# Hand-synchronised whole-network kernel for two layers: conformer convolution, stick-breaking attention and PEER expert lookup

A Trainium2 kernel in raw Bass, reviewed for correctness before it was run.

## The reference

~~~python
import math
import jax, jax.numpy as jnp
from jax import lax
import numpy as np
D_MODEL = 2048
BATCH = 1
SEQ = 256
DEPTH = 2
CHUNK = 64
N_A = DEPTH // 2
N_B = DEPTH - N_A
CONV_WIDTH = 31
SB_HEADS = 16
SB_HEAD_DIM = D_MODEL // SB_HEADS
Q_BLOCK = 128
PEER_HEADS = 8
N_KEYS = 128
N_EXPERTS = N_KEYS * N_KEYS
PEER_TOPK = 16
D_QUERY = 256
D_QHALF = D_QUERY // 2
TOKEN_BLOCK = 128
ALPHA = (2.0 * DEPTH) ** 0.25
DEEPNORM_BETA = (8.0 * DEPTH) ** -0.25
LN_EPS = 1e-5
kernel_name = "yoco_conformer_stickbreaking_peer"
def layer_norm(x, g, b):
    xf = x.astype(jnp.float32)
    mu = jnp.mean(xf, axis=-1, keepdims=True)
    var = jnp.mean(jnp.square(xf - mu), axis=-1, keepdims=True)
    y = (xf - mu) * lax.rsqrt(var + LN_EPS)
    return (y * g + b).astype(x.dtype)
def conformer_conv(x, w_in, b_in, w_dw, b_dw, ln_g, ln_b, w_out, b_out):
    h = x @ w_in + b_in
    a, gate = jnp.split(h, 2, axis=-1)
    h = a * jax.nn.sigmoid(gate)
    h = lax.conv_general_dilated(
        h, w_dw.astype(h.dtype), window_strides=(1,), padding=[(CONV_WIDTH - 1, 0)],
        dimension_numbers=("NWC", "WIO", "NWC"), feature_group_count=D_MODEL) + b_dw
    h = layer_norm(h, ln_g, ln_b)
    h = jax.nn.swish(h)
    return h @ w_out + b_out
def split_heads(t):
    b, s, _ = t.shape
    return t.reshape(b, s, SB_HEADS, SB_HEAD_DIM).transpose(0, 2, 1, 3)
def stick_breaking_attention(q, k, v):
    seq = q.shape[2]
    scale = SB_HEAD_DIM ** -0.5
    outs = []
    for blk in range(seq // Q_BLOCK):
        t0, t1 = blk * Q_BLOCK, (blk + 1) * Q_BLOCK
        qb = q[:, :, t0:t1]
        kb = k[:, :, :t1]
        vb = v[:, :, :t1]
        z = jnp.einsum("bhtd,bhsd->bhts", qb, kb,
                       preferred_element_type=jnp.float32) * scale
        t_idx = t0 + jnp.arange(Q_BLOCK)[:, None]
        s_idx = jnp.arange(t1)[None, :]
        mask = s_idx < t_idx
        log_one_minus = jnp.where(mask, jax.nn.log_sigmoid(-z), 0.0)
        log_rest = lax.cumsum(log_one_minus, axis=3, reverse=True) - log_one_minus
        att = jnp.where(mask, jnp.exp(jax.nn.log_sigmoid(z) + log_rest), 0.0)
        outs.append(jnp.einsum("bhts,bhsd->bhtd", att.astype(vb.dtype), vb))
    return jnp.concatenate(outs, axis=2)
def peer(x, w_q, sub_keys, u_tab, v_tab):
    b, s, d = x.shape
    n_tok = b * s
    xt = x.reshape(n_tok, d)
    q = (xt @ w_q).reshape(n_tok, PEER_HEADS, 2, D_QHALF)
    sc = jnp.einsum("thcd,hckd->thck", q, sub_keys,
                    preferred_element_type=jnp.float32)
    top_s, top_i = lax.top_k(sc, PEER_TOPK)
    cand_s = (top_s[:, :, 0, :, None] + top_s[:, :, 1, None, :]).reshape(
        n_tok, PEER_HEADS, PEER_TOPK * PEER_TOPK)
    cand_e = (top_i[:, :, 0, :, None] * N_KEYS + top_i[:, :, 1, None, :]).reshape(
        n_tok, PEER_HEADS, PEER_TOPK * PEER_TOPK)
    best_s, best_j = lax.top_k(cand_s, PEER_TOPK)
    experts = jnp.take_along_axis(cand_e, best_j, axis=-1)
    gates = jax.nn.softmax(best_s, axis=-1).astype(x.dtype)
    n_blk = n_tok // TOKEN_BLOCK
    def block_fn(args):
        xb, eb, gb = args
        u = u_tab[eb]
        h = jnp.einsum("thkd,td->thk", u, xb)
        coef = gb * jax.nn.gelu(h, approximate=False)
        return jnp.einsum("thk,thkd->td", coef, v_tab[eb])
    out = lax.map(block_fn, (xt.reshape(n_blk, TOKEN_BLOCK, d),
                             experts.reshape(n_blk, TOKEN_BLOCK, PEER_HEADS, PEER_TOPK),
                             gates.reshape(n_blk, TOKEN_BLOCK, PEER_HEADS, PEER_TOPK)))
    return out.reshape(b, s, d)
def setup_inputs(seed: int = 0) -> dict:
    key = jax.random.key(seed)
    ks = jax.random.split(key, 20)
    D = D_MODEL
    f32 = jnp.float32
    nrm = lambda k, shape, scale: jax.random.normal(k, shape, f32) * scale
    return {
        "x": jax.random.normal(ks[0], (BATCH, SEQ, D), f32),
        "conv_w_in": nrm(ks[1], (N_A, D, 2 * D), D ** -0.5),
        "conv_b_in": nrm(ks[2], (N_A, 2 * D), 0.02),
        "conv_w_dw": nrm(ks[3], (N_A, CONV_WIDTH, 1, D), CONV_WIDTH ** -0.5),
        "conv_b_dw": nrm(ks[4], (N_A, D), 0.02),
        "conv_ln_g": 1.0 + nrm(ks[5], (N_A, D), 0.02),
        "conv_ln_b": nrm(ks[6], (N_A, D), 0.02),
        "conv_w_out": nrm(ks[7], (N_A, D, D), D ** -0.5 * DEEPNORM_BETA),
        "conv_b_out": nrm(ks[8], (N_A, D), 0.02),
        "attn_w_kv": jnp.concatenate([
            nrm(ks[9], (D, D), D ** -0.5),
            nrm(ks[10], (D, D), D ** -0.5 * DEEPNORM_BETA)], axis=1),
        "attn_w_q": nrm(ks[11], (N_B, D, D), D ** -0.5),
        "attn_w_o": nrm(ks[12], (N_B, D, D), D ** -0.5 * DEEPNORM_BETA),
        "peer_w_q": nrm(ks[13], (DEPTH, D, PEER_HEADS * D_QUERY), D ** -0.5),
        "peer_sub_keys": nrm(ks[14], (DEPTH, PEER_HEADS, 2, N_KEYS, D_QHALF), D_QHALF ** -0.5),
        "peer_u": nrm(ks[15], (DEPTH, N_EXPERTS, D), D ** -0.5),
        "peer_v": nrm(ks[16], (DEPTH, N_EXPERTS, D), DEEPNORM_BETA),
        "ln_g": 1.0 + nrm(ks[17], (DEPTH, 2, D), 0.02),
        "ln_b": nrm(ks[18], (DEPTH, 2, D), 0.02),
    }
def reference(x, conv_w_in, conv_b_in, conv_w_dw, conv_b_dw, conv_ln_g, conv_ln_b,
              conv_w_out, conv_b_out, attn_w_kv, attn_w_q, attn_w_o,
              peer_w_q, peer_sub_keys, peer_u, peer_v, ln_g, ln_b):
    k_shared = None
    v_shared = None
    for i in range(DEPTH):
        if i < N_A:
            y = conformer_conv(x, conv_w_in[i], conv_b_in[i], conv_w_dw[i], conv_b_dw[i],
                               conv_ln_g[i], conv_ln_b[i], conv_w_out[i], conv_b_out[i])
        else:
            j = i - N_A
            q = split_heads(x @ attn_w_q[j])
            o = stick_breaking_attention(q, k_shared, v_shared)
            b, _, s, _ = o.shape
            y = o.transpose(0, 2, 1, 3).reshape(b, s, D_MODEL) @ attn_w_o[j]
        x = layer_norm(ALPHA * x + y, ln_g[i, 0], ln_b[i, 0])
        x = layer_norm(ALPHA * x + peer(x, peer_w_q[i], peer_sub_keys[i], peer_u[i], peer_v[i]),
                       ln_g[i, 1], ln_b[i, 1])
        if i == N_A - 1:
            kv = x @ attn_w_kv
            k_part, v_part = jnp.split(kv, 2, axis=-1)
            k_shared = split_heads(k_part)
            v_shared = split_heads(v_part)
    return x
_drawn_inputs = setup_inputs
def setup_inputs(seed=0):
    import zlib
    import numpy as np
    out = dict(_drawn_inputs(seed))
    spreads = {}
    factors = {}
    for name, (base, spread) in spreads.items():
        noise = np.random.default_rng([zlib.crc32(name.encode()), seed]).standard_normal(out[name].shape)
        drawn = base * np.exp(spread * noise) if base else spread * noise
        out[name] = __import__('jax').numpy.asarray(drawn.astype(out[name].dtype))
    for name, factor in factors.items():
        out[name] = (out[name] * factor).astype(out[name].dtype)
    return out
~~~

## The kernel

A first version; none has passed the check yet.

The kernel runs the whole two-layer network in one program with five engine streams and explicit semaphores. Weights stream through a four-slot ring, activations stay in SBUF in token and channel layouts, and each residual plus projection accumulates in PSUM before a layer norm. PEER routing uses top-8 instructions twice per table. Expert rows are then gathered by indirect DMA, reduced against the token on the vector engine, and added back through diagonal matmuls. Attention keeps keys on partitions, so the stick-breaking cumulative sum becomes a triangular matmul.

~~~python
from contextlib import ExitStack
import concourse.bass as bass
from concourse import mybir
F32 = mybir.dt.float32
U32 = mybir.dt.uint32
ALU = mybir.AluOpType
ACT = mybir.ActivationFunctionType
AX_X = mybir.AxisListType.X
P = 128
LN_EPS = 1e-5
TOPK = 16
RING = 4
LN_STEPS = 10
ROUTE_LOGITS = 122
ROUTE_INDEX = 135
ROUTE_STEPS = 138
def build(nc, x, conv_w_in, conv_b_in, conv_w_dw, conv_b_dw, conv_ln_g, conv_ln_b, conv_w_out, conv_b_out,
          attn_w_kv, attn_w_q, attn_w_o, peer_w_q, peer_sub_keys, peer_u, peer_v, ln_g, ln_b, out):
    _, S, D = x.shape
    KC = D // P
    TB = S // P
    W = conv_w_dw.shape[1]
    PAD = W - 1
    HEADS = D // P
    LAYERS, PH, _, NKEY, DQ = peer_sub_keys.shape
    HC = PH * 2
    NEXP = peer_u.shape[1]
    SLOTS = PH * TOPK
    GROUPS = SLOTS // RING
    ALPHA = (2.0 * LAYERS) ** 0.25
    SCALE = float(P) ** -0.5
    Q = D // 512
    PANELS = 8
    assert TB == 2 and KC == 16 and Q == 4 and NKEY == P and DQ == P and HC == KC
    P_OUT, P_WQ = 2 * PANELS, [3 * PANELS, 8 * PANELS]
    P_K, P_V, P_Q, P_O = 4 * PANELS, 5 * PANELS, 6 * PANELS, 7 * PANELS
    with ExitStack() as ctx:
        def sb(name, shape, dt=F32):
            return ctx.enter_context(nc.sbuf_tensor(name, shape, dt))
        def sem(name):
            return ctx.enter_context(nc.semaphore(name))
        ps = ctx.enter_context(nc.psum_tensor("ps", [P, 8, 512], F32))
        x_tok = sb("x_tok", [P, TB, D])
        x_chan = sb("x_chan", [P, KC, S])
        ring = sb("ring", [P, RING, 2 * D])
        ln_rows = sb("ln_rows", [P, 2, D])
        ident = sb("ident", [P, P])
        alpha_ident = sb("alpha_ident", [P, P])
        ones = sb("ones", [P, P])
        mean_ones = sb("mean_ones", [P, P])
        tri = sb("tri", [P, P])
        causal = sb("causal", [P, P])
        iota_i = sb("iota_i", [P, TOPK], mybir.dt.int32)
        iota_f = sb("iota_f", [P, TOPK])
        NB_IN = 2 * KC
        vec = sb("vec", [P, NB_IN + 3 * KC])
        taps = sb("taps", [P, W * KC])
        stats = sb("stats", [P, TB, Q, 6])
        mv = sb("mv", [P, TB, 2])
        lnv = sb("lnv", [P, TB, 4])
        index = sb("index", [P, TB, SLOTS], U32)
        gate = sb("gate", [P, TB, SLOTS])
        index_now = sb("index_now", [P, 2, RING], U32)
        h_now = sb("h_now", [P, RING])
        gelu_now = sb("gelu_now", [P, RING])
        coef_now = sb("coef_now", [P, RING])
        diag = sb("diag", [P, RING, P])
        key_s = sb("key_s", [P, HC, TOPK])
        key_i = sb("key_i", [P, HC, TOPK], U32)
        key_f = sb("key_f", [P, HC, TOPK])
        best_s = sb("best_s", [P, PH, TOPK])
        logits = sb("logits", [P, PH, TOPK])
        best_j = sb("best_j", [P, PH, TOPK], U32)
        row_j = sb("row_j", [P, 2, SLOTS], U32)
        row_f = sb("row_f", [P, 2, SLOTS])
        row_e = sb("row_e", [P, 2, SLOTS])
        gsum = sb("gsum", [P, 2, PH])
        work = sb("work", [P, 19500])
        def view(at, *shape):
            n = 1
            for d in shape:
                n *= d
            v = work[:, at:at + n]
            if len(shape) == 2:
                return v.rearrange("p (a b) -> p a b", a=shape[0])
            if len(shape) == 3:
                return v.rearrange("p (a b c) -> p a b c", a=shape[0], b=shape[1])
            return v
        conv = view(0, KC, S)
        squares = view(4096, KC, S)
        sig = view(8192, 2, S)
        hpad = view(8704, 2, PAD + S)
        acc_c = view(9300, 2, S)
        tap_c = view(9820, 2, W)
        ch_rstd = view(9900, 2, S)
        vec_raw = view(10500, P)
        taps_raw = view(10700, 4, P)
        bias_row = view(11300, D)
        q_chan = view(0, HC, S)
        score = view(4096, TB, HC * NKEY)
        pair_s = view(8192, PH, TOPK * TOPK)
        hot = view(10240, SLOTS, TOPK)
        sk_raw = view(16384, HC, P)
        sk_t = view(13400, HC, P)
        k_t = view(0, HEADS, S)
        v_tok = view(4096, TB, D)
        q_t = view(8192, HEADS, S)
        o_t = view(12288, HEADS, S)
        AW = S + P
        zc = view(16384, 2, AW)
        soft_a = view(16384 + 2 * AW, 2, AW)
        soft_b = view(16384 + 4 * AW, 2, AW)
        att = view(16384 + 6 * AW, 2, AW)
        consts = sem("consts")
        x_loaded, vec_loaded, bias_loaded = sem("x_loaded"), sem("vec_loaded"), sem("bias_loaded")
        rows_loaded, sk_loaded, stored = sem("rows_loaded"), sem("sk_loaded"), sem("stored")
        panel = [sem(f"panel{i}") for i in range(RING)]
        u_row = [sem(f"u_row{i}") for i in range(RING)]
        v_row = [sem(f"v_row{i}") for i in range(RING)]
        vec_t, vec_taken = sem("vec_t"), sem("vec_taken")
        xt_ready, xt_taken = sem("xt_ready"), sem("xt_taken")
        proj = sem("proj")
        chunk_taken = sem("chunk_taken")
        sig_ready = sem("sig_ready")
        glu_done = sem("glu_done")
        conv_steps = sem("conv_steps")
        ch_stat, ch_steps, ch_act = sem("ch_stat"), sem("ch_steps"), sem("ch_act")
        ln_steps = [sem(f"ln_steps{i}") for i in range(4)]
        ln_act = [sem(f"ln_act{i}") for i in range(4)]
        sk_ready, sk_taken = sem("sk_ready"), sem("sk_taken")
        score_ready, score_taken = sem("score_ready"), sem("score_taken")
        route = [sem(f"route{i}") for i in range(LAYERS)]
        route_exp = sem("route_exp")
        index_copied, pool_tick = sem("index_copied"), sem("pool_tick")
        u_used = sem("u_used")
        v_used = sem("v_used")
        gelu_done, coef_done, diag_done = sem("gelu_done"), sem("coef_done"), sem("diag_done")
        act_tick = sem("act_tick")
        v_taken = sem("v_taken")
        z_ready, rest_ready, o_ready = sem("z_ready"), sem("rest_ready"), sem("o_ready")
        z_abs, z_soft, z_logit, att_masked = sem("z_abs"), sem("z_soft"), sem("z_logit"), sem("att_masked")
        z_copied, z_log, att_exp, o_copied = sem("z_copied"), sem("z_log"), sem("att_exp"), sem("o_copied")
        u_tab = peer_u.rearrange("l e d -> (l e) d")
        v_tab = peer_v.rearrange("l e d -> (l e) d")
        def panel_chan(slot):
            return ring[:, slot, :].rearrange("p (c n) -> p c n", c=KC)
        def panel_tok(slot):
            return ring[:, slot, :].rearrange("p (c n) -> p c n", c=2)
        def row_tile(kind, i):
            return ring[:, 2 * kind + i // 2, (i % 2) * D:(i % 2 + 1) * D]
        def bank_cols(tb):
            return ps[:, Q * tb:Q * tb + Q, :].rearrange("p a b -> p (a b)")
        block = ctx.enter_context(nc.Block())
        @block.sync
        def _(sp):
            for tb in range(TB):
                sp.dma_start(x_tok[:, tb, :], x[0, tb * P:(tb + 1) * P, :]).then_inc(x_loaded, 16)
            def by_columns(w):
                return w.rearrange("(c p) n -> p c n", p=P)
            def load_chan(w, n, col, wait):
                if wait:
                    sp.wait_ge(proj, 2 * (n - RING + 1))
                sp.dma_start(panel_chan(n % RING), by_columns(w)[:, :, col:col + 256]).then_inc(panel[n % RING], 16)
            def load_tok(w, n, p):
                sp.wait_ge(proj, 2 * (n - RING + 1))
                sp.dma_start(panel_tok(n % RING), by_columns(w)[:, 2 * p:2 * p + 2, :]).then_inc(panel[n % RING], 16)
            def load_rows(n):
                if n:
                    sp.wait_ge(ln_steps[n - 1], TB * LN_STEPS)
                for i, w in enumerate((ln_g, ln_b)):
                    sp.dma_start(ln_rows[:, i, :], w[n // 2, n % 2:n % 2 + 1, :].partition_broadcast(P)) \
                      .then_inc(rows_loaded, 16)
            def load_keys(layer):
                sp.dma_start(sk_raw, peer_sub_keys[layer].rearrange("h c k d -> k (h c) d")).then_inc(sk_loaded, 16)
            w_in = conv_w_in[0]
            for n in range(RING):
                load_chan(w_in, n, (n % 2) * D + (n // 2) * 256, False)
                if n == 0:
                    sp.dma_start(vec_raw[0:NB_IN, :], conv_b_in.rearrange("l (r p) -> (l r) p", p=P)).then_inc(vec_loaded, 16)
                    for i, w in enumerate((conv_b_dw, conv_ln_g, conv_ln_b)):
                        at = NB_IN + i * KC
                        sp.dma_start(vec_raw[at:at + KC, :], w.rearrange("l (r p) -> (l r) p", p=P)).then_inc(vec_loaded, 16)
                    taps_by_row = conv_w_dw.rearrange("l w o (c p) -> (l w o c) p", p=P)
                    RT = W * KC // 4
                    sp.dma_start(taps_raw[0:RT, :, :], taps_by_row.rearrange("(r q) p -> q r p", q=RT)).then_inc(vec_loaded, 16)
            load_rows(0)
            sp.dma_start(bias_row[0:1, :], conv_b_out).then_inc(bias_loaded, 16)
            load_keys(0)
            with sp.Fori(1, 2 * PANELS // RING) as i:
                for s in range(RING):
                    sp.wait_ge(proj, 2 * RING * i + (2 * s - 2 * RING + 2))
                    sp.dma_start(panel_chan(s), by_columns(w_in)[:, :, bass.ds(i * 512 + ((s % 2) * D + (s // 2) * 256), 256)]) \
                      .then_inc(panel[s], 16)
            for p in range(PANELS):
                load_tok(conv_w_out[0], P_OUT + p, p)
            for p in range(PANELS):
                load_chan(peer_w_q[0], P_WQ[0] + p, p * 256, True)
            load_rows(1)
            for p in range(PANELS):
                if p == 0:
                    sp.wait_ge(u_used, RING + TB * SLOTS)
                if p == 2:
                    sp.wait_ge(v_used, RING + TB * SLOTS)
                load_chan(attn_w_kv, P_K + p, p * 256, True)
            load_rows(2)
            for p in range(PANELS):
                sp.wait_ge(proj, 2 * (P_V + p - RING + 1))
                sp.dma_start(panel_tok(p % RING), by_columns(attn_w_kv)[:, 2 * p:2 * p + 2, D:2 * D]).then_inc(panel[p % RING], 16)
            for p in range(PANELS):
                load_chan(attn_w_q[0], P_Q + p, p * 256, True)
            for p in range(PANELS):
                load_tok(attn_w_o[0], P_O + p, p)
                if p == RING - 1:
                    sp.wait_ge(o_copied, HEADS)
                    load_keys(1)
            for p in range(PANELS):
                load_chan(peer_w_q[1], P_WQ[1] + p, p * 256, True)
            load_rows(3)
            for tb in range(TB):
                sp.wait_ge(ln_steps[3], LN_STEPS * (tb + 1))
                sp.dma_start(out[0, tb * P:(tb + 1) * P, :], x_tok[:, tb, :]).then_inc(stored, 16)
            sp.wait_ge(stored, 16 * TB)
        @block.gpsimd
        def _(pool):
            pool.memset(ones[:, :], 1.0).then_inc(consts, 1)
            pool.memset(mean_ones[:, :], 1.0 / D).then_inc(consts, 1)
            pool.iota(iota_i[:, :], pattern=[[1, TOPK]], base=0, channel_multiplier=0).then_inc(consts, 1)
            pool.wait_ge(consts, 3)
            pool.affine_select(ident[:, :], ones[:, :], pattern=[[-1, P]], base=0, channel_multiplier=1,
                               compare_op=ALU.is_equal, fill=0.0).then_inc(consts, 1)
            pool.affine_select(tri[:, :], ones[:, :], pattern=[[-1, P]], base=0, channel_multiplier=1,
                               compare_op=ALU.is_ge, fill=0.0).then_inc(consts, 1)
            pool.affine_select(causal[:, :], ones[:, :], pattern=[[1, P]], base=0, channel_multiplier=-1,
                               compare_op=ALU.is_gt, fill=0.0).then_inc(consts, 1)
            pool.tensor_copy(iota_f[:, :], iota_i[:, :]).then_inc(consts, 1)
            pool.wait_ge(consts, 7)
            pool.tensor_scalar(alpha_ident[:, :], ident[:, :], ALPHA, None, ALU.mult).then_inc(consts, 1)
            for layer in range(LAYERS):
                for tb in range(TB):
                    pool.wait_ge(route[layer], ROUTE_STEPS * tb + ROUTE_INDEX)
                    if tb == 0:
                        pool.wait_ge(proj, 2 * (P_WQ[layer] + PANELS))
                    base = (layer * TB + tb) * GROUPS
                    with pool.Fori(0, GROUPS // 2) as i:
                        for half in range(2):
                            pool.tensor_copy(index_now[:, half, :],
                                             index[:, tb, bass.ds(i * (2 * RING) + half * RING, RING)]).then_inc(index_copied, 1)
                            pool.wait_ge(index_copied, i * 2 + (base + half + 1))
                            pool.sem_inc(pool_tick, 1)
                            pool.wait_ge(u_used, i * (2 * RING) + ((base + half) * RING + RING))
                            pool.sem_inc(pool_tick, 1)
                            for s in range(RING):
                                pool.indirect_dma_start(
                                    row_tile(0, s), None, u_tab,
                                    bass.IndirectOffsetOnAxis(ap=index_now[:, half, s:s + 1], axis=0)).then_inc(u_row[s], 16)
                            pool.wait_ge(v_used, i * (2 * RING) + ((base + half) * RING + RING))
                            pool.sem_inc(pool_tick, 1)
                            for s in range(RING):
                                pool.indirect_dma_start(
                                    row_tile(1, s), None, v_tab,
                                    bass.IndirectOffsetOnAxis(ap=index_now[:, half, s:s + 1], axis=0)).then_inc(v_row[s], 16)
        @block.tensor
        def _(pe):
            pe.sem_inc(v_used, RING)
            def turn_x(n):
                for tb in range(TB):
                    if n == 0:
                        pe.wait_ge(x_loaded, 16 * TB)
                        pe.wait_ge(vec_taken, 2)
                    else:
                        pe.wait_ge(ln_steps[n - 1], LN_STEPS * (tb + 1))
                    for j in range(KC // 4):
                        for c in range(4):
                            mm = pe.transpose(ps[:, Q * tb + j, c * P:(c + 1) * P],
                                              x_tok[:, tb, (4 * j + c) * P:(4 * j + c + 1) * P], ident[:, :])
                        mm.then_inc(xt_ready, 1)
            def project_chan(n0, taken0):
                with pe.Fori(0, PANELS // RING) as i:
                    for s in range(RING):
                        pe.wait_ge(panel[s], i * 16 + 16 * (n0 // RING + 1))
                        for m in range(2):
                            j = 2 * s + m
                            pe.wait_ge(chunk_taken, i * 8 + (taken0 + j + 1))
                            for k in range(KC):
                                mm = pe.matmul(ps[:, j, 0:S], panel_chan(s)[:, k, m * P:(m + 1) * P], x_chan[:, k, :],
                                               start=(k == 0), stop=(k == KC - 1))
                            mm.then_inc(proj, 1)
            def project_tok(n0, operand, first, ready):
                for p in range(PANELS):
                    n = n0 + p
                    pe.wait_ge(panel[n % RING], 16 * (n // RING + 1))
                    for kk in range(2):
                        k = 2 * p + kk
                        ready(k)
                        for tb in range(TB):
                            for q in range(Q):
                                mm = pe.matmul(ps[:, Q * tb + q, :], operand[:, k, tb * P:(tb + 1) * P],
                                               panel_tok(n % RING)[:, kk, q * 512:(q + 1) * 512],
                                               start=(first and k == 0), stop=(k == KC - 1), skip_group_check=True)
                    mm.then_inc(proj, 2)
            def residual(tb, q):
                return pe.matmul(ps[:, Q * tb + q, :], alpha_ident[:, :], x_tok[:, tb, q * 512:(q + 1) * 512],
                                 start=True, stop=True, skip_group_check=True)
            pe.wait_ge(consts, 8)
            pe.wait_ge(vec_loaded, 16 * 5)
            nv = NB_IN + 3 * KC
            pe.transpose(ps[:, 0, 0:nv], vec_raw[0:nv, :], ident[0:nv, 0:nv]).then_inc(vec_t, 1)
            RT = W * KC // 4
            for r in range(4):
                mm = pe.transpose(ps[:, 1, r * RT:(r + 1) * RT], taps_raw[0:RT, r, :], ident[0:RT, 0:RT])
            mm.then_inc(vec_t, 1)
            turn_x(0)
            pe.wait_ge(xt_taken, KC // 4 * TB)
            with pe.Fori(0, 2 * PANELS // RING) as i:
                for pair in range(2):
                    for kind in range(2):
                        s = 2 * pair + kind
                        pe.wait_ge(panel[s], i * 16 + 16)
                        for m in range(2):
                            bank = 2 * pair + m
                            if kind == 0:
                                pe.wait_ge(glu_done, i * 4 + (bank + 1))
                            for k in range(KC):
                                mm = pe.matmul(ps[:, bank, kind * S:(kind + 1) * S], panel_chan(s)[:, k, m * P:(m + 1) * P],
                                               x_chan[:, k, :], start=(k == 0), stop=(k == KC - 1))
                            mm.then_inc(proj, 1)
            def residual_bias(tb, q):
                residual(tb, q)
                pe.matmul(ps[:, Q * tb + q, :], ones[0:1, :], bias_row[0:1, q * 512:(q + 1) * 512],
                          start=False, stop=True, skip_group_check=True)
            pe.wait_ge(glu_done, 4 + KC)
            pe.wait_ge(bias_loaded, 16)
            for b in range(6):
                residual_bias(b // Q, b % Q)
            for k in range(KC):
                pe.wait_ge(conv_steps, (W + 1) * (k + 2))
                mm = pe.matmul(ps[:, 7, 0:S], mean_ones[:, :], conv[:, k, :], start=(k == 0), stop=(k == KC - 1))
            mm.then_inc(ch_stat, 1)
            for k in range(KC):
                pe.wait_ge(ch_act, k // 4 + 1)
                mm = pe.matmul(ps[:, 6, 0:S], mean_ones[:, :], squares[:, k, :], start=(k == 0), stop=(k == KC - 1))
            mm.then_inc(ch_stat, 1)
            pe.wait_ge(ch_steps, 5)
            residual_bias(1, 2)
            residual_bias(1, 3)
            project_tok(P_OUT, conv, False, lambda k: pe.wait_ge(ch_act, 6 + k))
            def peer(layer):
                turn_x(1 + 2 * layer)
                pe.wait_ge(sk_loaded, 16 * (layer + 1))
                for j in range(HC // 4):
                    pe.wait_ge(xt_taken, 8 * (1 + 2 * layer) + j + 1)
                    for c in range(4):
                        mm = pe.transpose(ps[:, j, c * P:(c + 1) * P], sk_raw[:, 4 * j + c, :], ident[:, :])
                    mm.then_inc(sk_ready, 1)
                pe.wait_ge(xt_taken, 8 * (2 + 2 * layer))
                pe.wait_ge(sk_taken, 4 * (layer + 1))
                project_chan(P_WQ[layer], 48 * layer)
                for tb in range(TB):
                    for hc in range(HC):
                        j = Q * tb + hc // 4
                        pe.wait_ge(chunk_taken, 8 + 48 * layer + (hc + 1 if hc >= 8 else KC))
                        mm = pe.matmul(ps[:, j, (hc % 4) * P:(hc % 4 + 1) * P], q_chan[:, hc, tb * P:(tb + 1) * P],
                                       sk_t[:, hc, :], start=True, stop=True)
                        if hc % 4 == 3:
                            mm.then_inc(score_ready, 1)
                for tb in range(TB):
                    pe.wait_ge(score_taken, 8 * layer + 4 * (tb + 1))
                    for q in range(Q):
                        residual(tb, q)
                    base = (layer * TB + tb) * GROUPS
                    with pe.Fori(0, GROUPS) as i:
                        for s in range(RING):
                            pe.wait_ge(diag_done, i * RING + (base * RING + s + 1))
                            pe.wait_ge(v_row[s], i * 16 + (base + 1) * 16)
                            for q in range(Q):
                                mm = pe.matmul(ps[:, Q * tb + q, :], diag[:, s, :], row_tile(1, s)[:, q * 512:(q + 1) * 512],
                                               start=False, stop=True, skip_group_check=True)
                            mm.then_inc(v_used, 1)
            peer(0)
            turn_x(2)
            pe.wait_ge(xt_taken, 24)
            project_chan(P_K, 16)
            pe.wait_ge(chunk_taken, 8 + 32)
            project_tok(P_V, x_chan, True, lambda k: None)
            pe.wait_ge(v_taken, 8)
            project_chan(P_Q, 32)
            pe.wait_ge(chunk_taken, 8 + 48)
            for it in range(HEADS + 2):
                if it < HEADS:
                    h = it
                    if h >= 2:
                        pe.wait_ge(z_copied, h - 1)
                        pe.wait_ge(z_soft, 2 * (h - 1))
                    pe.matmul(ps[:, h % 2, 0:S], k_t[:, h, 0:P], q_t[:, h, :], start=True, stop=True)
                    pe.matmul(ps[:, h % 2, S:AW], k_t[:, h, P:S], q_t[:, h, P:S], start=True, stop=True).then_inc(z_ready, 1)
                if 1 <= it <= HEADS:
                    h = it - 1
                    b = 2 + h % 2
                    pe.wait_ge(z_soft, 2 * (h + 1))
                    if h >= 2:
                        pe.wait_ge(z_logit, h - 1)
                    pe.matmul(ps[:, b, 0:S], tri[:, :], soft_b[:, h % 2, 0:S], start=True, stop=False, skip_group_check=True)
                    pe.matmul(ps[:, b, P:S], ones[:, :], soft_b[:, h % 2, S:AW], start=False, stop=True, skip_group_check=True)
                    pe.matmul(ps[:, b, S:AW], tri[:, :], soft_b[:, h % 2, S:AW], start=True, stop=True,
                              skip_group_check=True).then_inc(rest_ready, 1)
                if it >= 2:
                    h = it - 2
                    b = 4 + h % 2
                    pe.wait_ge(att_masked, h + 1)
                    if h >= 2:
                        pe.wait_ge(o_copied, h - 1)
                    pe.matmul(ps[:, b, 0:S], v_tok[:, 0, h * P:(h + 1) * P], att[:, h % 2, 0:S],
                              start=True, stop=False, skip_group_check=True)
                    pe.matmul(ps[:, b, P:S], v_tok[:, 1, h * P:(h + 1) * P], att[:, h % 2, S:AW],
                              start=False, stop=True, skip_group_check=True).then_inc(o_ready, 1)
            pe.wait_ge(o_copied, HEADS)
            for b in range(8):
                residual(b // Q, b % Q)
            project_tok(P_O, o_t, False, lambda k: None)
            peer(1)
        @block.scalar
        def _(act):
            act.sem_inc(chunk_taken, 8)
            def take_x(n):
                for b in range(8):
                    tb, j = b // Q, b % Q
                    act.wait_ge(xt_ready, 8 * n + b + 1)
                    act.activation(x_chan[:, 4 * j:4 * j + 4, tb * P:(tb + 1) * P],
                                   ps[:, b, :].rearrange("p (a b) -> p a b", a=4), ACT.Copy).then_inc(xt_taken, 1)
            def take_chunks(to, n0, scale):
                for j in range(KC):
                    act.wait_ge(proj, 2 * n0 + j + 1)
                    act.activation(to[:, j, :], ps[:, j % 8, 0:S], ACT.Copy, scale=scale).then_inc(chunk_taken, 1)
            def norm(n, tb):
                v = lnv[:, tb, :]
                act.wait_ge(ln_steps[n], LN_STEPS * tb + 6)
                act.activation(v[:, 1:2], v[:, 0:1], ACT.Sqrt).then_inc(ln_act[n], 1)
                act.wait_ge(ln_steps[n], LN_STEPS * tb + 8)
                act.activation(x_tok[:, tb, :], bank_cols(tb), ACT.Identity, scale=v[:, 2:3], bias=v[:, 3:4]).then_inc(ln_act[n], 1)
            act.wait_ge(vec_t, 1)
            act.activation(vec[:, :], ps[:, 0, 0:NB_IN + 3 * KC], ACT.Copy).then_inc(vec_taken, 1)
            act.wait_ge(vec_t, 2)
            act.activation(taps[:, :], ps[:, 1, 0:W * KC], ACT.Copy).then_inc(vec_taken, 1)
            take_x(0)
            act.wait_ge(vec_taken, 2)
            with act.Fori(0, KC // 4) as i:
                for b in range(4):
                    act.wait_ge(proj, i * 8 + (4 * (b // 2) + b % 2 + 3))
                    act.sem_inc(act_tick, 1)
                    act.wait_ge(glu_done, i * 4 + (b + 3))
                    act.sem_inc(act_tick, 1)
                    act.activation(sig[:, b % 2, :], ps[:, b, S:2 * S], ACT.Sigmoid,
                                   bias=vec[:, bass.ds(i * 4 + (KC + b), 1)]).then_inc(sig_ready, 1)
            for q in range(4):
                act.wait_ge(ch_steps, q + 1)
                act.activation(squares[:, 4 * q:4 * q + 4, :], conv[:, 4 * q:4 * q + 4, :], ACT.Square).then_inc(ch_act, 1)
            act.wait_ge(ch_steps, 5)
            act.activation(ch_rstd[:, 1, :], ch_rstd[:, 0, :], ACT.Sqrt).then_inc(ch_act, 1)
            for k in range(KC):
                act.wait_ge(ch_steps, 7 + k // 4)
                act.activation(conv[:, k, :], conv[:, k, :], ACT.Silu, scale=vec[:, NB_IN + KC + k:NB_IN + KC + k + 1],
                               bias=vec[:, NB_IN + 2 * KC + k:NB_IN + 2 * KC + k + 1]).then_inc(ch_act, 1)
            def peer(layer):
                for tb in range(TB):
                    norm(2 * layer, tb)
                take_x(1 + 2 * layer)
                for j in range(4):
                    act.wait_ge(sk_ready, 4 * layer + j + 1)
                    act.activation(sk_t[:, 4 * j:4 * j + 4, :], ps[:, j, :].rearrange("p (a b) -> p a b", a=4),
                                   ACT.Copy).then_inc(sk_taken, 1)
                take_chunks(q_chan, P_WQ[layer], 1.0)
                for b in range(8):
                    act.wait_ge(score_ready, 8 * layer + b + 1)
                    act.activation(score[:, b // Q, (b % Q) * 512:(b % Q + 1) * 512], ps[:, b, :], ACT.Copy).then_inc(score_taken, 1)
                for tb in range(TB):
                    act.wait_ge(route[layer], ROUTE_STEPS * tb + ROUTE_LOGITS)
                    act.activation(logits[:, :, :], logits[:, :, :], ACT.Exp).then_inc(route_exp, 1)
                for tb in range(TB):
                    base = (layer * TB + tb) * GROUPS
                    with act.Fori(0, GROUPS) as i:
                        act.wait_ge(u_used, i * RING + (base * RING + 2 * RING))
                        act.activation(gelu_now[:, :], h_now[:, :], ACT.Gelu).then_inc(gelu_done, 1)
                        act.wait_ge(coef_done, i + (base + 1))
                        for s in range(RING):
                            act.wait_ge(v_used, i * RING + (base * RING + s + 1))
                            act.activation(diag[:, s, :], ident[:, :], ACT.Copy, scale=coef_now[:, s:s + 1]).then_inc(diag_done, 1)
                    norm(2 * layer + 1, tb)
            peer(0)
            take_x(2)
            take_chunks(k_t, P_K, 1.0)
            act.wait_ge(proj, 2 * (P_V + PANELS))
            for b in range(8):
                act.activation(v_tok[:, b // Q, (b % Q) * 512:(b % Q + 1) * 512], ps[:, b, :], ACT.Copy).then_inc(v_taken, 1)
            take_chunks(q_t, P_Q, SCALE)
            act.preload_act_table_set("natural_log_exp_and_others")
            for it in range(HEADS + 2):
                if it < HEADS:
                    h = it
                    act.wait_ge(z_ready, h + 1)
                    if h >= 2:
                        act.wait_ge(z_logit, h - 1)
                    act.activation(zc[:, h % 2, :], ps[:, h % 2, 0:AW], ACT.Copy).then_inc(z_copied, 1)
                    act.wait_ge(z_abs, h + 1)
                    act.activation(soft_a[:, h % 2, :], soft_a[:, h % 2, :], ACT.Exp, scale=-1.0).then_inc(z_log, 1)
                    act.wait_ge(z_log, 2 * h + 1)
                    act.activation(soft_a[:, h % 2, :], soft_a[:, h % 2, :], ACT.Ln, bias=1.0).then_inc(z_log, 1)
                if 1 <= it <= HEADS:
                    h = it - 1
                    act.wait_ge(z_logit, h + 1)
                    if h >= 2:
                        act.wait_ge(o_ready, h - 1)
                    act.activation(att[:, h % 2, :], soft_a[:, h % 2, :], ACT.Exp).then_inc(att_exp, 1)
                if it >= 2:
                    h = it - 2
                    act.wait_ge(o_ready, h + 1)
                    act.activation(o_t[:, h, :], ps[:, 4 + h % 2, 0:S], ACT.Copy).then_inc(o_copied, 1)
            peer(1)
        @block.vector
        def _(dve):
            dve.sem_inc(u_used, RING)
            dve.sem_inc(glu_done, 4)
            dve.memset(hpad[:, :, 0:PAD], 0.0).then_inc(conv_steps, W + 1)
            dve.wait_ge(vec_taken, 2)
            taps_by = taps[:, :].rearrange("p (w c) -> p w c", c=KC)
            STEPS = W + 1
            with dve.Fori(0, KC // 4) as i:
                for b in range(4):
                    e = b % 2
                    at = (b + 1) * STEPS
                    dve.wait_ge(sig_ready, i * 4 + (b + 1))
                    dve.scalar_tensor_tensor(out=hpad[:, e, PAD:], in0=ps[:, b, 0:S], scalar=vec[:, bass.ds(i * 4 + b, 1)],
                                             in1=sig[:, e, :], op0=ALU.add, op1=ALU.mult).then_inc(glu_done, 1)
                    dve.tensor_copy(tap_c[:, e, :], taps_by[:, :, bass.ds(i * 4 + b, 1)].rearrange("p w c -> p (w c)")) \
                       .then_inc(conv_steps, 1)
                    dve.wait_ge(conv_steps, i * (4 * STEPS) + (at + 1))
                    dve.wait_ge(glu_done, i * 4 + (4 + b + 1))
                    dve.tensor_scalar(acc_c[:, e, :], hpad[:, e, 0:S], tap_c[:, e, 0:1],
                                      vec[:, bass.ds(i * 4 + (NB_IN + b), 1)], ALU.mult, ALU.add).then_inc(conv_steps, 1)
                    for w in range(1, W):
                        dve.wait_ge(conv_steps, i * (4 * STEPS) + (at + 1 + w))
                        to = acc_c[:, e, :] if w < W - 1 else conv[:, bass.ds(i * 4 + b, 1), :].rearrange("p a b -> p (a b)")
                        dve.scalar_tensor_tensor(out=to, in0=hpad[:, e, w:w + S], scalar=tap_c[:, e, w:w + 1],
                                                 in1=acc_c[:, e, :], op0=ALU.mult, op1=ALU.add).then_inc(conv_steps, 1)
            dve.wait_ge(ch_stat, 1)
            for q in range(4):
                c = conv[:, 4 * q:4 * q + 4, :]
                dve.tensor_tensor(out=c, in0=c, in1=ps[:, 7:8, 0:S].to_broadcast([P, 4, S]), op=ALU.subtract).then_inc(ch_steps, 1)
            dve.wait_ge(ch_stat, 2)
            dve.tensor_scalar(ch_rstd[:, 0, :], ps[:, 6, 0:S], LN_EPS, None, ALU.add).then_inc(ch_steps, 1)
            dve.wait_ge(ch_act, 5)
            dve.reciprocal(ch_rstd[:, 0, :], ch_rstd[:, 1, :]).then_inc(ch_steps, 1)
            dve.wait_ge(ch_steps, 6)
            for q in range(4):
                c = conv[:, 4 * q:4 * q + 4, :]
                dve.tensor_tensor(out=c, in0=c, in1=ch_rstd[:, 0:1, :].to_broadcast([P, 4, S]), op=ALU.mult).then_inc(ch_steps, 1)
            def norm(n, blocks):
                for tb in blocks:
                    at = LN_STEPS * tb
                    for q in range(Q):
                        dve.bn_stats(stats[:, tb, q, :], ps[:, Q * tb + q, :]).then_inc(ln_steps[n], 1)
                    dve.wait_ge(ln_steps[n], at + 4)
                    dve.bn_aggr(mv[:, tb, :], stats[:, tb, :, :]).then_inc(ln_steps[n], 1)
                    dve.wait_ge(ln_steps[n], at + 5)
                    dve.tensor_scalar(lnv[:, tb, 0:1], mv[:, tb, 1:2], LN_EPS, None, ALU.add).then_inc(ln_steps[n], 1)
                    dve.wait_ge(ln_act[n], 2 * tb + 1)
                    dve.reciprocal(lnv[:, tb, 2:3], lnv[:, tb, 1:2]).then_inc(ln_steps[n], 1)
                    dve.wait_ge(ln_steps[n], at + 7)
                    dve.scalar_tensor_tensor(out=lnv[:, tb, 3:4], in0=mv[:, tb, 0:1], scalar=-1.0, in1=lnv[:, tb, 2:3],
                                             op0=ALU.mult, op1=ALU.mult).then_inc(ln_steps[n], 1)
                    dve.wait_ge(ln_act[n], 2 * tb + 2)
                    dve.wait_ge(rows_loaded, 32 * (n + 1))
                    dve.tensor_tensor(out=x_tok[:, tb, :], in0=x_tok[:, tb, :], in1=ln_rows[:, 0, :], op=ALU.mult).then_inc(ln_steps[n], 1)
                    dve.wait_ge(ln_steps[n], at + 9)
                    dve.tensor_tensor(out=x_tok[:, tb, :], in0=x_tok[:, tb, :], in1=ln_rows[:, 1, :], op=ALU.add).then_inc(ln_steps[n], 1)
            def top16(values, indices, table, rows, at, done):
                for r in range(rows):
                    dve.max(values(r)[:, 0:8], table(r)).then_inc(done, 1)
                dve.wait_ge(done, at + rows)
                for r in range(rows):
                    dve.max_index(indices(r)[:, 0:8], values(r)[:, 0:8], table(r)).then_inc(done, 1)
                dve.wait_ge(done, at + 2 * rows)
                for r in range(rows):
                    dve.match_replace(table(r), values(r)[:, 0:8], table(r), -3.0e38).then_inc(done, 1)
                dve.wait_ge(done, at + 3 * rows)
                for r in range(rows):
                    dve.max(values(r)[:, 8:16], table(r)).then_inc(done, 1)
                dve.wait_ge(done, at + 4 * rows)
                for r in range(rows):
                    dve.max_index(indices(r)[:, 8:16], values(r)[:, 8:16], table(r)).then_inc(done, 1)
                dve.wait_ge(done, at + 5 * rows)
            def routing(layer, tb):
                done = route[layer]
                at = ROUTE_STEPS * tb
                dve.wait_ge(score_taken, 8 * layer + 4 * (tb + 1))
                top16(lambda r: key_s[:, r, :], lambda r: key_i[:, r, :],
                      lambda r: score[:, tb, r * NKEY:(r + 1) * NKEY], HC, at, done)
                halves = key_s[:, :, :].rearrange("p (h c) k -> p h c k", c=2)
                dve.tensor_tensor(out=pair_s[:, :, :].rearrange("p h (a b) -> p h a b", a=TOPK),
                                  in0=halves[:, :, 0, :].unsqueeze(3).to_broadcast([P, PH, TOPK, TOPK]),
                                  in1=halves[:, :, 1, :].unsqueeze(2).to_broadcast([P, PH, TOPK, TOPK]),
                                  op=ALU.add).then_inc(done, 1)
                dve.wait_ge(done, at + 81)
                top16(lambda r: best_s[:, r, :], lambda r: best_j[:, r, :], lambda r: pair_s[:, r, :], PH, at + 81, done)
                dve.tensor_tensor(out=logits[:, :, :], in0=best_s[:, :, :],
                                  in1=best_s[:, :, 0:1].to_broadcast([P, PH, TOPK]), op=ALU.subtract).then_inc(done, 1)
                flat_j = best_j[:, :, :].rearrange("p h k -> p (h k)")
                dve.tensor_scalar(row_j[:, 0, :], flat_j, 4, None, ALU.logical_shift_right).then_inc(done, 1)
                dve.tensor_scalar(row_j[:, 1, :], flat_j, TOPK - 1, None, ALU.bitwise_and).then_inc(done, 1)
                dve.wait_ge(done, at + 124)
                dve.tensor_copy(row_f[:, 0, :], row_j[:, 0, :]).then_inc(done, 1)
                dve.tensor_copy(row_f[:, 1, :], row_j[:, 1, :]).then_inc(done, 1)
                dve.tensor_copy(key_f[:, :, :], key_i[:, :, :]).then_inc(done, 1)
                dve.wait_ge(done, at + 127)
                keys = key_f[:, :, :].rearrange("p (h c) k -> p h c k", c=2)
                hot_hk = hot[:, :, :].rearrange("p (h k) a -> p h k a", h=PH)
                for c in range(2):
                    dve.tensor_tensor(out=hot[:, :, :], in0=row_f[:, c, :].unsqueeze(2).to_broadcast([P, SLOTS, TOPK]),
                                      in1=iota_f[:, :].unsqueeze(1).to_broadcast([P, SLOTS, TOPK]), op=ALU.is_equal).then_inc(done, 1)
                    dve.wait_ge(done, at + 128 + 3 * c)
                    dve.tensor_tensor(out=hot_hk, in0=hot_hk, in1=keys[:, :, c, :].unsqueeze(2).to_broadcast([P, PH, TOPK, TOPK]),
                                      op=ALU.mult).then_inc(done, 1)
                    dve.wait_ge(done, at + 129 + 3 * c)
                    dve.tensor_reduce(row_e[:, c, :], hot[:, :, :], AX_X, ALU.add).then_inc(done, 1)
                    dve.wait_ge(done, at + 130 + 3 * c)
                dve.scalar_tensor_tensor(out=row_e[:, 0, :], in0=row_e[:, 0, :], scalar=float(NKEY), in1=row_e[:, 1, :],
                                         op0=ALU.mult, op1=ALU.add).then_inc(done, 1)
                dve.wait_ge(done, at + 134)
                dve.tensor_scalar(index[:, tb, :], row_e[:, 0, :], float(layer * NEXP), None, ALU.add).then_inc(done, 1)
                dve.wait_ge(route_exp, TB * layer + tb + 1)
                dve.tensor_reduce(gsum[:, 0, :], logits[:, :, :], AX_X, ALU.add).then_inc(done, 1)
                dve.wait_ge(done, at + 136)
                dve.reciprocal(gsum[:, 1, :], gsum[:, 0, :]).then_inc(done, 1)
                dve.wait_ge(done, at + 137)
                dve.tensor_tensor(out=gate[:, tb, :].rearrange("p (h k) -> p h k", k=TOPK), in0=logits[:, :, :],
                                  in1=gsum[:, 1, :].unsqueeze(2).to_broadcast([P, PH, TOPK]), op=ALU.mult).then_inc(done, 1)
                dve.wait_ge(done, at + 138)
            def peer(layer):
                dve.wait_ge(proj, 2 * (P_WQ[layer]))
                norm(2 * layer, range(TB))
                for tb in range(TB):
                    routing(layer, tb)
                for tb in range(TB):
                    base = (layer * TB + tb) * GROUPS
                    with dve.Fori(0, GROUPS) as i:
                        for s in range(RING):
                            dve.wait_ge(u_row[s], i * 16 + (base + 1) * 16)
                            dve.scalar_tensor_tensor(out=row_tile(0, s), in0=row_tile(0, s), scalar=1.0, in1=x_tok[:, tb, :],
                                                     op0=ALU.mult, op1=ALU.mult, accum_out=h_now[:, s:s + 1]).then_inc(u_used, 1)
                        if layer or tb:
                            dve.wait_ge(diag_done, i * RING + base * RING)
                        dve.wait_ge(gelu_done, i + (base + 1))
                        dve.tensor_tensor(out=coef_now[:, :], in0=gelu_now[:, :], in1=gate[:, tb, bass.ds(i * RING, RING)],
                                          op=ALU.mult).then_inc(coef_done, 1)
                    dve.wait_ge(v_used, RING + (base + GROUPS) * RING)
                    norm(2 * layer + 1, [tb])
            peer(0)
            for it in range(HEADS + 1):
                if it < HEADS:
                    h = it
                    e = h % 2
                    z = ps[:, e, 0:AW]
                    dve.wait_ge(z_copied, h + 1)
                    if h >= 2:
                        dve.wait_ge(att_exp, h - 1)
                    dve.scalar_tensor_tensor(out=soft_a[:, e, :], in0=z, scalar=-1.0, in1=zc[:, e, :],
                                             op0=ALU.mult, op1=ALU.max).then_inc(z_abs, 1)
                    dve.wait_ge(z_log, 2 * h + 2)
                    if h >= 2:
                        dve.wait_ge(rest_ready, h - 1)
                    dve.scalar_tensor_tensor(out=soft_b[:, e, :], in0=z, scalar=0.0, in1=soft_a[:, e, :],
                                             op0=ALU.max, op1=ALU.add).then_inc(z_soft, 1)
                    dve.wait_ge(z_soft, 2 * h + 1)
                    diagonal = soft_b[:, e, :].rearrange("p (a b) -> p a b", b=P)[:, 0:3:2, :]
                    dve.tensor_tensor(out=diagonal, in0=diagonal, in1=causal[:, :].unsqueeze(1).to_broadcast([P, 2, P]),
                                      op=ALU.mult).then_inc(z_soft, 1)
                if it >= 1:
                    h = it - 1
                    e = h % 2
                    dve.wait_ge(rest_ready, h + 1)
                    dve.wait_ge(z_copied, h + 1)
                    dve.tensor_tensor(out=soft_a[:, e, :], in0=zc[:, e, :], in1=ps[:, 2 + e, 0:AW], op=ALU.subtract).then_inc(z_logit, 1)
                    dve.wait_ge(att_exp, h + 1)
                    diagonal = att[:, e, :].rearrange("p (a b) -> p a b", b=P)[:, 0:3:2, :]
                    dve.scalar_tensor_tensor(out=diagonal, in0=diagonal, scalar=1.0,
                                             in1=causal[:, :].unsqueeze(1).to_broadcast([P, 2, P]),
                                             op0=ALU.min, op1=ALU.mult).then_inc(att_masked, 1)
            peer(1)
_INS = ["x", "conv_w_in", "conv_b_in", "conv_w_dw", "conv_b_dw", "conv_ln_g", "conv_ln_b", "conv_w_out", "conv_b_out",
        "attn_w_kv", "attn_w_q", "attn_w_o", "peer_w_q", "peer_sub_keys", "peer_u", "peer_v", "ln_g", "ln_b"]
def kernel(**inputs):
    import numpy as np
    import concourse.bacc as bacc
    from concourse.bass_utils import run_bass_kernel_spmd
    nc = bacc.Bacc("TRN2", target_bir_lowering=False, num_devices=1)
    arrays, args = {}, []
    for name in _INS:
        a = np.ascontiguousarray(inputs[name])
        arrays[f"in_{name}"] = a
        args.append(nc.dram_tensor(f"in_{name}", a.shape, mybir.dt.from_np(a.dtype), kind="ExternalInput").ap())
    out = nc.dram_tensor("out_dram", inputs["x"].shape, F32, kind="ExternalOutput").ap()
    build(nc, *args, out)
    r = run_bass_kernel_spmd(nc, [arrays], core_ids=[0])
    return r.results[0]["out_dram"]
~~~

## The check

The check is the build for the chip, then a run in the instruction-level simulator with its race detector on. The run must end, and the outputs must be finite and agree with the reference within bounds. The ways it can end:

A. it passes
B. a data race: two accesses to the same memory (SBUF, PSUM or DRAM) that nothing orders, a PSUM bank conflict among them
C. a semaphore race: a wait that different increments can meet, or an increment or clear that is not ordered with a wait and can change what the wait sees
D. deadlock or hang: instructions wait on each other for ever, whether the build finds the cycle, the simulator stops, or the run times out
E. NaN or inf turns up in an output or on the way
F. wrong values: finite, but they differ from the reference by more than the check allows
G. a read of memory that was never written or still holds another tile's data, or an access out of bounds
H. the build refuses the kernel: no space, an operand or instruction that the hardware rules do not allow, or a check of the builder such as low-precision accumulation
I. the chip stops the program with an error

## The review, before the run

**Space.** The SBUF tensors add up to about 210,350 bytes per partition, against roughly 212,990 usable. This fits with about 2.6 KB to spare. The last `work` view, `att`, ends at 16384 + 8·384 = 19456, below 19500. PSUM is one tensor of eight banks.

**Ring and `proj`.** Every panel adds 2 to `proj`, and panel n waits for `2 * (n - RING + 1)`. The rolled load gives 8i+2s−6, which is the same number. Expert rows take slots 0–1 (u) and 2–3 (v). Pool waits for `2 * (P_WQ[layer] + PANELS)`. The K panels wait for `u_used` and `v_used` at 4+256. Safe.

**Convolution counts.** Each channel chunk adds 1+1+30 = 32 to `conv_steps`, on top of the memset's 32, so `(W + 1) * (k + 2)` is exact. The `proj` offsets 3, 4, 7 and 8 match the gate groups. The gate's `start=True` in the same bank clears only written-bits, and the `a` group has already finished. The `glu_done` waits keep PE off banks still being read. Tap order and left padding match the reference.

**Norms.** Each token block has 10 increments: 4+1+1+1+1+1+1. ACT waits at 6 and 8, and `ln_rows` is reloaded only at 20. PE reuses a bank only at `LN_STEPS * (tb + 1)`.

**Routing.** Increments run 80, 81, 121, 122 (logits), 124, 127, 133, 134, 135 (index), 138. These match `ROUTE_LOGITS`, `ROUTE_INDEX` and `ROUTE_STEPS`. Same-engine reads after writes have waits. Index arithmetic is exact in fp32.

**Gather loop, global group G.**
- Pool waits for 4G+4 on `u_used` and `v_used`, so all rows of earlier groups have been consumed.
- `index_now[half]` is rewritten two groups later, when both DMAs of G−2 have been consumed.
- Each `u_row[s]` and `v_row[s]` has one DMA in flight.
- `diag` waits for 4G+s+1 on `v_used`, which means row s of G−1 has been consumed.
- `h_now` is protected by `gelu_done`, and `gelu_now` by `coef_done`.

**Least trusted place.** `if layer or tb: dve.wait_ge(diag_done, i * RING + base * RING)` drops the guard for all 32 trips of the first token block, not only the first trip. There, `coef_now` for G is written after `gelu_done` ≥ G+1 alone. The last reader is the ACT `diag` activation of G−1, which precedes Gelu G on the same engine. The Trainium skill's PSUM page describes ScalarE's queue as strict FIFO and says engine-attached increments fire at completion. Gelu G's increment therefore follows those reads. Other waits, such as `score_taken` ≥ 4 with later copies in flight, already rely on in-order completion. This closes unless the detector ignores ACT order.

**Attention.**
- `tri` includes s' ≥ s, so z minus the sum equals log_sigmoid plus log_rest.
- Blocks 0 and 2 are masked. Block 1 is entirely valid.
- The third rest matmul's `start=True` comes after the accumulation into columns 128:256.
- Two-deep reuse of `zc`, `soft_a`, `soft_b`, `att` and banks 0–5 is guarded by waits on head h−2.
- Tracing the first four iterations across PE, ACT and DVE finds no cycle.
- `load_keys(1)` overwrites `zc`, `soft_a` and part of `soft_b` only after `o_copied` reaches 16.

**Peer accumulation in PSUM.** `residual` opens each full bank with `start=True`. Later matmuls use `start=False`, so the bits are set and the products add. The skill's PSUM page supports this, with one open group per bank here. DVE waits for all `v_used` before `bn_stats`.

**Uninitialised reads.** `vec` reads 80 written columns and `taps` reads 496. z and rest fill all 384 columns. `hpad`'s padding is zeroed and waited for.

**Numerics.** Everything is fp32. The variance receives epsilon before the square root. Softplus uses |z|, and `min(att, 1)` bounds masked entries. A near-tie in top-k could swap one low-gate expert, with small effect.

**Residual risk.** This is a large first build with many register-valued waits, dynamic slices, `partition_broadcast` of a [1, 2048] row, and `accum_out` on `scalar_tensor_tensor`. No line shown makes any of them illegal.

Chances: A 57%, B 12%, C 4%, D 5%, E 3%, F 6%, G 3%, H 9%, I 1%.

Forecast: A

## The result

The version passed the check.

## Why

The run shows that this version builds, ends, draws no complaint from the race detector, and agrees with the reference. No variant was run, so every slip below is reasoned from the code and not run.

**`coef_now` in the first token block.** In code order, ACT issues the four `diag` copies of group G−1, which read `coef_now`, and then Gelu of group G. DVE rewrites `coef_now` only after `dve.wait_ge(gelu_done, i + (base + 1))`. Gelu G's increment therefore comes after those reads if ACT works in order. The Trainium skill's PSUM page says the ScalarE queue is strict FIFO and that engine-attached updates fire on completion. For later blocks, `diag_done` at 4G states the same thing directly. If Gelu G could be issued before the copies of G−1, the first block would have no such order (not run).

**Gather rings.** `u_used` and `v_used` both start at 4. Pool's waits reduce to 4G+4, so the u rows of groups before G are consumed before G's u gathers are issued, and the v rows before its v gathers. `index_now` is copied before group G's own waits. By then the waits of G−1 have shown groups up to G−2 consumed, and G−2 is the last user of that half. With only one half, the copy could overwrite indices that the gathers of G−1 still read (not run).

**`diag` and `h_now`.** ACT waits for `v_used` at 4G+s+1. Less the initial 4, that is row s of group G−1. DVE has already waited for Gelu of the earlier group before it writes `h_now` again. An initial credit of 8 instead of 4 would let ACT overwrite a `diag` slot still in use (not run).

**Handing the ring over.** Pool waits for `proj` at `2 * (P_WQ[layer] + PANELS)` before it puts expert rows in the weight slots. The K panels return to slots 0–1 only after `u_used` reaches 260, and to slots 2–3 after `v_used` reaches 260.

**PSUM accumulation.** `residual` writes each full bank with `start=True`, and the two output projections and the expert rows follow with `start=False`. In the rest banks, the third matmul's `start=True` clears written-bits, but it comes after the ones-matmul has already added into columns 128:256. Placed before that matmul, it would make the ones-matmul overwrite instead of add (not run).

**Attention operands.** |z| is formed as `in0=z` from PSUM and `in1=zc` from SBUF. The skill's PSUM page says a second PSUM input on VectorE reads as zeros; the `zc` copy avoids that. `tri` keeps s' ≥ s, so z minus the sum is the log-sigmoid plus the log of the remaining stick. The causal mask falls on blocks 0 and 2 only, since block 1 is wholly in the past.

**Depthwise convolution.** Each chunk adds 32 to `conv_steps` after the memset's 32, so chunk k ends at 32(k+2), the value PE waits for. Each tap waits for the tap before it. Without that wait, `acc_c` could be read while the previous tap was still writing it (not run).

**Routing.** The steps count to 122 for the logits, 135 for the index and 138 in all, which match the three constants. One extra instruction with an increment before the index write would release Pool early (not run).

**Not settled.** The pass does not show how wide the numerical margin was, whether any top-k choice was nearly tied, or whether the detector used ACT's order in the way argued above.

## On a chip

The Trainium skill's page on ScalarE activation LUTs says the tables are not fp32-exact and that sqrt's budget is loose. Real engine and DMA timing is open. That the waits hold under any timing rests on the code, since no chip run is shown.

## The review in hindsight

The forecast was right. The deciding step was closing the least trusted place with an order instead of an impression. It saw that the `diag_done` guard is missing for the whole first block and named the last reader of `coef_now`. It then showed that Gelu G follows that reader on ACT, so that `gelu_done` carries the order. The counts for `proj`, `conv_steps`, routing and the gather credits were given as numbers and agree with the code.

Two gaps are real, though neither changed the outcome. The review did not check VectorE's limit of one tensor input from PSUM, although the |z| step, whose `zc` copy stays inside that limit, depends on it. Its deadlock argument for attention stops at "the first four iterations". The general case can be closed from the waits: each producer lies in an earlier iteration, or earlier in the same iteration in the order PE's three steps, `z_copied`, `z_abs`, `z_log`, `z_soft`, `z_logit`, `att_exp`, `att_masked`, `o_copied`, and that order agrees with the program order of all three engines.

## What to carry to other kernels

Where a guard is skipped for a first block, find the last reader of the buffer and look for another wait that already implies that reader has finished, such as the increment attached to a later compute instruction on the same in-order engine. For credit-started rings, subtract the initial credit and write down which row of which group each wait proves consumed. In PSUM, check that no `start=True` falls between the matmuls of an open group in its bank, and that a VectorE instruction takes at most one tensor input from PSUM.
